# Reworked kernel tail: last down-projection product split in two, RMS epsilon folded into the square root, final stores shared between two DMA queues

A Trainium2 kernel in raw Bass, reviewed for correctness before it was run.

## The reference

~~~python
import math
import jax, jax.numpy as jnp
from jax import lax
import numpy as np
D_MODEL = 2048
BATCH = 1
SEQ = 256
DEPTH = 1
N_MEM = 256
D_MIX = D_MODEL
RET_WIDTH = D_MIX // 2
LRU_WIDTH = D_MIX - RET_WIDTH
RET_HEADS = 4
RET_HEAD_DIM = RET_WIDTH // RET_HEADS
RET_CHUNK = 128
ROPE_BASE = 10000.0
LRU_BLOCKS = 8
LRU_BLOCK_DIM = LRU_WIDTH // LRU_BLOCKS
LRU_CONV = 4
LRU_C = 8.0
XA_HEADS = 4
XA_HEAD_DIM = D_MODEL // XA_HEADS
D_FF = 5632
FFN_CONV = 3
EPS = 1e-6
IN_COLS = 4 * RET_WIDTH + 2 * LRU_WIDTH
kernel_name = 'hymba_retention_rglru_block'
def rms_norm(x, g):
    xf = x.astype(jnp.float32)
    y = xf * lax.rsqrt(jnp.mean(xf * xf, axis=-1, keepdims=True) + EPS)
    return (y * g.astype(jnp.float32)).astype(x.dtype)
def causal_dwconv(x, w, b):
    K, C = w.shape
    y = lax.conv_general_dilated(x, w[:, None, :].astype(x.dtype), window_strides=(1,),
                                 padding=((K - 1, 0),), dimension_numbers=('NWC', 'WIO', 'NWC'),
                                 feature_group_count=C)
    return y + b.astype(x.dtype)
def rotary(t, pos):
    half = t.shape[-1] // 2
    inv = ROPE_BASE ** (-jnp.arange(half, dtype=jnp.float32) / half)
    ang = pos.astype(jnp.float32)[..., None] * inv
    cos = jnp.cos(ang)[:, :, None, :]
    sin = jnp.sin(ang)[:, :, None, :]
    t1, t2 = t[..., :half], t[..., half:]
    return jnp.concatenate([t1 * cos - t2 * sin, t1 * sin + t2 * cos], axis=-1)
def retention(q, k, v):
    B, S, H, Dk = q.shape
    Dv = v.shape[-1]
    C = RET_CHUNK
    N = S // C
    log_g = jnp.log(1.0 - 2.0 ** (-5.0 - jnp.arange(H, dtype=jnp.float32)))
    idx = jnp.arange(C, dtype=jnp.float32)
    diff = idx[:, None] - idx[None, :]
    intra = jnp.where(diff >= 0, jnp.exp(log_g[:, None, None] * jnp.maximum(diff, 0.0)), 0.0)
    q_dec = jnp.exp(log_g[:, None] * (idx + 1.0))[None, :, :, None]
    k_dec = jnp.exp(log_g[:, None] * (C - 1.0 - idx))[None, :, :, None]
    chunk_dec = jnp.exp(log_g * C)[None, :, None, None]
    def to_chunks(t):
        return t.reshape(B, N, C, H, t.shape[-1]).transpose(1, 0, 3, 2, 4)
    def step(state, qkv):
        qc, kc, vc = qkv
        s = jnp.einsum('bhid,bhjd->bhij', qc, kc) * intra
        inner = jnp.einsum('bhij,bhje->bhie', s, vc)
        cross = jnp.einsum('bhid,bhde->bhie', qc * q_dec, state)
        state = state * chunk_dec + jnp.einsum('bhjd,bhje->bhde', kc * k_dec, vc)
        return state, inner + cross
    state0 = jnp.zeros((B, H, Dk, Dv), jnp.float32)
    _, out = lax.scan(step, state0, (to_chunks(q), to_chunks(k), to_chunks(v)))
    return out.transpose(1, 0, 3, 2, 4).reshape(B, S, H, Dv)
def rg_lru(u, w_a, b_a, w_x, b_x, lam):
    B, S, W = u.shape
    uf = u.astype(jnp.float32)
    ub = uf.reshape(B, S, LRU_BLOCKS, LRU_BLOCK_DIM)
    r = jax.nn.sigmoid(jnp.einsum('bsnc,ncd->bsnd', ub, w_a.astype(jnp.float32)) + b_a.astype(jnp.float32)).reshape(B, S, W)
    i = jax.nn.sigmoid(jnp.einsum('bsnc,ncd->bsnd', ub, w_x.astype(jnp.float32)) + b_x.astype(jnp.float32)).reshape(B, S, W)
    log_a = LRU_C * r * jax.nn.log_sigmoid(lam.astype(jnp.float32))
    a = jnp.exp(log_a)
    b = jnp.sqrt(-jnp.expm1(2.0 * log_a)) * (i * uf)
    def combine(lhs, rhs):
        a1, b1 = lhs
        a2, b2 = rhs
        return a1 * a2, a2 * b1 + b2
    _, h = lax.associative_scan(combine, (a, b), axis=1)
    return h.astype(u.dtype)
def hybrid_mixer(xn, pos, w_in, ret_g, conv_w, conv_b, w_a, b_a, w_x, b_x, lam, w_out):
    B, S, _ = xn.shape
    h = xn @ w_in
    R, L = RET_WIDTH, LRU_WIDTH
    q, k, v, g, u, y = jnp.split(h, [R, 2 * R, 3 * R, 4 * R, 4 * R + L], axis=-1)
    shp = (B, S, RET_HEADS, RET_HEAD_DIM)
    rq = rotary(q.reshape(shp).astype(jnp.float32), pos)
    rk = rotary(k.reshape(shp).astype(jnp.float32), pos) * (RET_HEAD_DIM ** -0.5)
    rv = v.reshape(shp).astype(jnp.float32)
    ret = retention(rq, rk, rv)
    ret = ret * lax.rsqrt(jnp.mean(ret * ret, axis=-1, keepdims=True) + EPS)
    ret = (ret.reshape(B, S, R) * ret_g.astype(jnp.float32) * jax.nn.silu(g.astype(jnp.float32))).astype(xn.dtype)
    uc = causal_dwconv(u, conv_w, conv_b)
    lru = rg_lru(uc, w_a, b_a, w_x, b_x, lam) * jax.nn.gelu(y)
    return jnp.concatenate([ret, lru], axis=-1) @ w_out
def cross_attend(xn, memn, wq, wk, wv, wo):
    B, S, _ = xn.shape
    M = memn.shape[1]
    q = (xn @ wq).reshape(B, S, XA_HEADS, XA_HEAD_DIM)
    k = (memn @ wk).reshape(B, M, XA_HEADS, XA_HEAD_DIM)
    v = (memn @ wv).reshape(B, M, XA_HEADS, XA_HEAD_DIM)
    scores = jnp.einsum('bshd,bmhd->bhsm', q, k).astype(jnp.float32) * (XA_HEAD_DIM ** -0.5)
    p = jax.nn.softmax(scores, axis=-1).astype(v.dtype)
    o = jnp.einsum('bhsm,bmhd->bshd', p, v).reshape(B, S, XA_HEADS * XA_HEAD_DIM)
    return o @ wo
def conv_ffn(xn, w_up, conv_w, conv_b, w_down):
    h = causal_dwconv(xn @ w_up, conv_w, conv_b)
    a, b = jnp.split(h, 2, axis=-1)
    return (jax.nn.silu(a) * b) @ w_down
def setup_inputs(seed: int = 0) -> dict:
    key = jax.random.key(seed)
    ks = jax.random.split(key, 28)
    f32 = jnp.float32
    def nrm(k, shape, fan_in):
        return jax.random.normal(k, shape, f32) * (fan_in ** -0.5)
    def gain(k, shape):
        return 1.0 + 0.02 * jax.random.normal(k, shape, f32)
    def bias(k, shape):
        return 0.01 * jax.random.normal(k, shape, f32)
    x = jax.random.normal(ks[0], (BATCH, SEQ, D_MODEL), f32)
    mem = jax.random.normal(ks[1], (BATCH, N_MEM, D_MODEL), f32)
    offset = jax.random.randint(ks[2], (BATCH, 1), 0, 4096, dtype=jnp.int32)
    positions = (offset + jnp.arange(SEQ, dtype=jnp.int32)[None, :]).astype(jnp.int32)
    u = jax.random.uniform(ks[12], (DEPTH, LRU_WIDTH), f32, minval=0.9, maxval=0.999)
    a0 = u ** (1.0 / LRU_C)
    rg_lambda = jnp.log(a0) - jnp.log1p(-a0)
    return {
        'x': x,
        'mem': mem,
        'positions': positions,
        'norm1_g': gain(ks[3], (DEPTH, D_MODEL)),
        'w_in': nrm(ks[4], (DEPTH, D_MODEL, IN_COLS), D_MODEL),
        'ret_g': gain(ks[5], (DEPTH, RET_WIDTH)),
        'rg_conv_w': nrm(ks[6], (DEPTH, LRU_CONV, LRU_WIDTH), LRU_CONV),
        'rg_conv_b': bias(ks[7], (DEPTH, LRU_WIDTH)),
        'rg_wa': nrm(ks[8], (DEPTH, LRU_BLOCKS, LRU_BLOCK_DIM, LRU_BLOCK_DIM), LRU_BLOCK_DIM),
        'rg_ba': bias(ks[9], (DEPTH, LRU_BLOCKS, LRU_BLOCK_DIM)),
        'rg_wx': nrm(ks[10], (DEPTH, LRU_BLOCKS, LRU_BLOCK_DIM, LRU_BLOCK_DIM), LRU_BLOCK_DIM),
        'rg_bx': bias(ks[11], (DEPTH, LRU_BLOCKS, LRU_BLOCK_DIM)),
        'rg_lambda': rg_lambda,
        'w_out': nrm(ks[13], (DEPTH, D_MIX, D_MODEL), D_MIX),
        'norm2_g': gain(ks[14], (DEPTH, D_MODEL)),
        'norm_mem_g': gain(ks[15], (DEPTH, D_MODEL)),
        'xa_wq': nrm(ks[16], (DEPTH, D_MODEL, D_MODEL), D_MODEL),
        'xa_wk': nrm(ks[17], (DEPTH, D_MODEL, D_MODEL), D_MODEL),
        'xa_wv': nrm(ks[18], (DEPTH, D_MODEL, D_MODEL), D_MODEL),
        'xa_wo': nrm(ks[19], (DEPTH, D_MODEL, D_MODEL), D_MODEL),
        'norm3_g': gain(ks[20], (DEPTH, D_MODEL)),
        'ffn_w_up': nrm(ks[21], (DEPTH, D_MODEL, 2 * D_FF), D_MODEL),
        'ffn_conv_w': nrm(ks[22], (DEPTH, FFN_CONV, 2 * D_FF), FFN_CONV),
        'ffn_conv_b': bias(ks[23], (DEPTH, 2 * D_FF)),
        'ffn_w_down': nrm(ks[24], (DEPTH, D_FF, D_MODEL), D_FF),
        'final_g': gain(ks[25], (D_MODEL,)),
    }
def reference(x, mem, positions, norm1_g, w_in, ret_g, rg_conv_w, rg_conv_b, rg_wa, rg_ba,
              rg_wx, rg_bx, rg_lambda, w_out, norm2_g, norm_mem_g, xa_wq, xa_wk, xa_wv, xa_wo,
              norm3_g, ffn_w_up, ffn_conv_w, ffn_conv_b, ffn_w_down, final_g):
    for l in range(DEPTH):
        x = x + hybrid_mixer(rms_norm(x, norm1_g[l]), positions, w_in[l], ret_g[l],
                             rg_conv_w[l], rg_conv_b[l], rg_wa[l], rg_ba[l], rg_wx[l], rg_bx[l],
                             rg_lambda[l], w_out[l])
        memn = rms_norm(mem, norm_mem_g[l])
        x = x + cross_attend(rms_norm(x, norm2_g[l]), memn, xa_wq[l], xa_wk[l], xa_wv[l], xa_wo[l])
        x = x + conv_ffn(rms_norm(x, norm3_g[l]), ffn_w_up[l], ffn_conv_w[l], ffn_conv_b[l], ffn_w_down[l])
    return rms_norm(x, final_g)
_drawn_inputs = setup_inputs
def setup_inputs(seed=0):
    import zlib
    import numpy as np
    out = dict(_drawn_inputs(seed))
    spreads = {}
    factors = {'norm1_g': 3.171,
     'ret_g': 6.429,
     'rg_conv_b': 3.195,
     'rg_ba': 8.0,
     'rg_bx': 8.0,
     'norm2_g': 8.0,
     'norm_mem_g': 8.0,
     'norm3_g': 12.353,
     'ffn_conv_b': 24.126,
     'final_g': 7.406}
    for name, (base, spread) in spreads.items():
        noise = np.random.default_rng([zlib.crc32(name.encode()), seed]).standard_normal(out[name].shape)
        drawn = base * np.exp(spread * noise) if base else spread * noise
        out[name] = __import__('jax').numpy.asarray(drawn.astype(out[name].dtype))
    for name, factor in factors.items():
        out[name] = (out[name] * factor).astype(out[name].dtype)
    return out
~~~

## The kernel before

This version passed the check below.

Parts that the change does not touch are left out, as marked.

~~~python
from contextlib import ExitStack
import numpy as np
import concourse.bass as bass
from concourse import mybir
F32 = mybir.dt.float32
F32R = mybir.dt.float32r
I32 = mybir.dt.int32
ALU = mybir.AluOpType
ACT = mybir.ActivationFunctionType
AX_X = mybir.AxisListType.X
ds = bass.ds
P = 128
D = 2048
T = 256
TT = T // P
KT = D // P
R = 1024
RH = 4
RD = R // RH
LB = 8
XH = 4
XD = D // XH
FF = 5632
EPS = 1e-6
NF = FF // P
GF = 4
NG = NF // GF
CG = 512
NCG = D // CG
C_VM, C_KM = 0, 16
C_YU = C_KM + KT
C_V = C_YU + 16
C_H = C_V + 8
C_OP = C_H + 6 * RH
C_Q = C_OP + 16
C_XO = C_Q + KT
C_F = C_XO + 16
NC = C_F + 2 * NF + NF
W_YU, W_H, W_Q = 0, 16, 40
PAN = 1024
WIDE_ORDER = ((0, 0), (0, 1), (0, 2), (1, 0), (1, 1), (1, 2), (0, 3), (1, 3))
VM_ORDER = ((0, 0), (1, 0), (0, 1), (1, 1), (0, 2), (1, 2), (0, 3), (1, 3))
WARM = 9
MEM_PIECES = ((0, 1), (1, 2), (2, 4), (4, 8), (8, 12), (12, 16))
O_GM, O_G1, O_G2, O_G3 = 0, KT, 2 * KT, 3 * KT
O_RETG = 4 * KT
O_CW = O_RETG + R // P
O_CB = O_CW + 4 * LB
O_BA, O_BX, O_LAM = O_CB + LB, O_CB + 2 * LB, O_CB + 3 * LB
O_INV = O_LAM + LB
O_FC = O_INV + 1
NCOL = O_FC + 4 * 2 * NF
# ... lines 53 to 73 left out
def build(nc, stream, cols, xin, memin, xt_in, memt_in, first_in, pos, gates, decay, ident_in, gfin_in, out):
    with ExitStack() as ctx:
        def sb(name, shape, dt=F32):
            return ctx.enter_context(nc.sbuf_tensor(name, shape, dt))
        def sem(name):
            return ctx.enter_context(nc.semaphore(name))
# ... lines 80 to 83 left out
        with ExitStack() as lent:
            lent.enter_context(nc.sbuf_tensor("mix_low", [P, 12, 2, T], F32))
            q_rows = lent.enter_context(nc.sbuf_tensor("q_rows", [P, TT, XD], F32))
            q_blocks = lent.enter_context(nc.sbuf_tensor("q_blocks", [P, 4, 4, TT, 32], F32))
# ... lines 88 to 104 left out
        with ExitStack() as early:
            gel, dmask, scrg, scr, vbuf = (early.enter_context(nc.sbuf_tensor(n, shape, F32)) for n, shape in (
# ... lines 107 to 124 left out
        Q_BANKS = (4, 0, 4, 2)
# ... lines 126 to 129 left out
        ps = ctx.enter_context(nc.psum_tensor("ps", [P, 8, 512], F32))
# ... lines 131 to 173 left out
        def q_move(i, q):
            return (tmp[q * 32:(q + 1) * 32, 0:4, :].rearrange("p j (t i b) -> p j t i b", t=TT, i=4)[:, :, :, i, :],
                    q_blocks[i * 32:(i + 1) * 32, q])
        def mem_tile(f):
            return kT[:, f, :] if f else first_mem[:, KT:]
        def two(bank):
            return bank.rearrange("p (a b) -> p a b", a=2)
        block = ctx.enter_context(nc.Block())
        @block.sync
        def _(sp):
            def load_mem(r):
                k0, k1 = MEM_PIECES[r]
                sp.dma_start(kT[:, k0:k1, :], memt_in[:, k0:k1, :]).then_inc(mem_in[r], 16)
            def load_panel(s):
                sp.dma_start(raw[:, s, :], stream[s]).then_inc(raw_landed[s], 16)
            def load_halves(s, between=None):
                sp.dma_start(raw[:, s, :CG], stream[s, :, :CG]).then_inc(half_landed[s], 16)
                if between:
                    between()
                sp.dma_start(raw[:, s, CG:], stream[s, :, CG:]).then_inc(raw_landed[s], 16)
            load_halves(0, lambda: load_mem(1))
            load_mem(2)
            load_halves(1)
            load_panel(2)
            load_panel(3)
            load_mem(3)
            with sp.Fori(1, NC // 2) as m:
                for s in range(4):
                    sp.wait_ge(lo_done, 4 * m + (s - 3))
                    sp.dma_start(raw[:, s, :], stream[4 * m + s]).then_inc(raw_landed[s], 16)
            for tt in range(TT):
                for i, n in enumerate((0, 3, 2, 1)):
                    sp.wait_ge(out_ready[i % 2], 2 * tt + (i // 2 + 1))
                    sp.dma_start(out[tt * P:(tt + 1) * P, n * CG:(n + 1) * CG],
                                 zout[:, tt, n * CG:(n + 1) * CG]).then_inc(out_sem, 16)
            sp.wait_ge(out_sem, 16 * 4 * TT)
        @block.gpsimd
        def _(pool):
            nc.gpsimd.memset(ones[:], 1.0).then_inc(ones_set, 1)
            pool.wait_ge(raw_landed[1], 16)
            pool.dma_start(ident[:], ident_in).then_inc(ident_in_s, 16)
            pool.dma_start(scr[:, 2, :].bitcast(I32), pos).then_inc(pos_in, 16)
            pool.wait_ge(lru_lo, LB)
            pool.dma_start(xres[:], xin.rearrange("(t p) d -> p t d", p=P)).then_inc(xres_in, 16)
            pool.wait_ge(sc_done, XH)
            pool.dma_start(gfin, gfin_in).then_inc(gfin_sem, 16)
        @block.tensor
        def _(pe):
            def mm(o, l, r, start, stop):
                return nc.tensor.matmul(o, l, r, start=start, stop=stop, skip_group_check=True)
            def narrow(m, pr, lhs, at={}, pairs=0):
                acc = ps[:, 4 + pr, :]
                for s in range(2):
                    pe.wait_ge(lo_done, 4 * m + (2 * pr + s + 1))
                    kk = 8 * s
                    while kk < 8 * s + 8:
                        if kk in at:
                            pairs = at[kk]() or pairs
                        ks = range(kk, kk + 2 if pairs else kk + 1)
                        pairs = max(pairs - 1, 0)
                        for k in ks:
                            mm(acc, whi[:, 2 * pr + s, (k - 8 * s) * P:(k - 8 * s + 1) * P],
                               lhs[:, k].rearrange("p a b -> p (a b)"), k == 0, False)
                        for k in ks:
                            last = mm(acc[:, :T], wlo[:, 2 * pr + s, (k - 8 * s) * P:(k - 8 * s + 1) * P],
                                      lhs[:, k, 0, :], False, k == KT - 1)
                        kk += len(ks)
                    last.then_inc(panels_used, 1)
            def wide(m, pr, lhs, kts, banks, start, stop, mid=None, before=None):
                for s in range(2):
                    if not before:
                        pe.wait_ge(lo_done, 4 * m + (2 * pr + s + 1))
                    for k in range(2):
# ... lines 247 to 252 left out
                        for tt in range(TT):
# ... lines 254 to 258 left out
                            last = mm(o, x_lo, hi, False, end)
                    last.then_inc(panels_used, 1)
                    if s == 0 and mid:
                        mid()
            def row_of():
                pe.wait_ge(diag_ready, 1)
                for tt in range(TT):
                    last = mm(bankA[:, tt * P:(tt + 1) * P], ones[:], tmp[:, 6, tt * P:(tt + 1) * P], True, True)
                last.then_inc(row_done, 1)
            def norm_tr(g):
                pe.wait_ge(stage_ready, 2 * g + 2)
                for j in range(4):
# ... lines 271 to 276 left out
                    if j % 2:
                        last.then_inc(nt_tr, 1)
            def first_use(n, kt, s, k):
                pe.wait_ge(mt_lo, kt + 1)
                if k == 0:
                    pe.wait_ge(lo_done, 2 * n + s + 1)
            def opening(g):
                for kt in range(4):
# ... lines 285 to 298 left out
                    if kt % 2:
                        last.then_inc(panels_used, 1)
            pe.wait_ge(ones_set, 1)
            for i in range(WARM):
# ... lines 303 to 315 left out
            def gates_of(n1):
                pe.wait_ge(uc_ready, n1)
                pe.wait_ge(gw_in, 16 * n1)
                mm(bankA[:, :T], gw[:, :P], scr[:, 3, :], True, True)
                mm(bankA[:, T:], gw[:, P:], scr[:, 3, :], True, True).then_inc(gates_done, 1)
            pe.wait_ge(xt_lo, KT - 2)
            narrow(C_YU // 2, 0, xT, {KT - 2: lambda: wait_for(xt_lo, KT)})
# ... lines 323 to 329 left out
            def ret_scores(h):
# ... lines 331 to 333 left out
                for e in range(2):
                    last = mm(bankA[:, T:T + P], scr[:, 2 + e, P:], scr[:, e, P:], e == 0, e == 1)
                last.then_inc(s_done, 1)
            def ret_out(h):
                pe.wait_ge(sm_ready, 2 * h + 2)
# ... lines 339 to 341 left out
                mm(bankB[:, RD:], s0[:, P:2 * P], v0, True, False)
                mm(bankB[:, RD:], s0[:, 2 * P:3 * P], v1, False, True).then_inc(r_done, 1)
            def ret_tr(h1):
                pe.wait_ge(rn_ready, 2 * h1)
                for e in range(2):
                    for it in range(TT):
                        last = nc.tensor.transpose(bankA[:, e * T + it * P:e * T + (it + 1) * P],
                                                   scr[:, 6 + it, e * P:(e + 1) * P], ident[:])
                last.then_inc(t_done, 1)
            def head(h, tail):
                m = C_H // 2 + 3 * h
# ... lines 353 to 377 left out
            def scores(h1):
                pe.wait_ge(k_ready, h1)
                pe.wait_ge(qT_ready, h1)
                for tt in range(TT):
                    o, t = bankA[:, tt * T:(tt + 1) * T], slice(tt * P, (tt + 1) * P)
                    for f in range(4):
                        mm(o, q_hi[:, f, t], k_head[:, 0, f, :], f == 0, False)
                        mm(o, q_hi[:, f, t], k_head[:, 1, f, :], False, False)
                        last = mm(o, q_lo[:, f, t], k_head[:, 0, f, :], False, f == 3)
                last.then_inc(sc_done, 1)
            def probs_tr(h1):
                pe.wait_ge(pn_ready, 2 * h1)
                for mt in range(2):
                    for tt in range(TT):
                        last = nc.tensor.transpose(bankB[:, mt * T + tt * P:mt * T + (tt + 1) * P],
                                                   scr[:, tt, mt * P:(mt + 1) * P], ident[:])
                last.then_inc(pt_done, 1)
            def attend(h1):
                pe.wait_ge(pT_ready, h1)
                pe.wait_ge(v_ready, h1)
                for j in range(4):
                    o = (bankA, bankB)[j // 2][:, j % 2 * T:(j % 2 + 1) * T]
                    for mt in range(2):
# ... lines 401 to 403 left out
                        last = mm(o, v_lo, p_head[:, 0, mt, :], False, mt == 1)
                last.then_inc(pv_done, 1)
            for h in range(XH):
                for n in range(4):
# ... lines 408 to 416 left out
            for half in range(2):
                for n, (g, kp) in enumerate(WIDE_ORDER):
# ... lines 419 to 422 left out
                        mid = lambda: attend(XH - 1)
                    elif half == 0 and 2 <= n < 5:
                        mid = lambda: (scores, probs_tr, attend)[n - 2](XH)
                    elif n == 7 and half:
                        mid = lambda: norm_tr(6)
                    wide(C_XO // 2 + 4 * half + n // 2, n % 2, mixT, range(4 * kp, 4 * kp + 4), 2 * g, kp == 0, kp == 3, mid)
            def up_wide(m, half, first=False):
                for kp in range(4):
                    n = 4 * half + kp
                    if first:
                        pe.wait_ge(nt_lo, KT + 4 * kp + 4)
                    wide(m + n // 2, n % 2, xT, range(4 * kp, 4 * kp + 4), 4 + 2 * half, kp == 0, kp == 3,
                         (lambda: norm_tr(7)) if first and kp == 0 else None)
            def down(m, g, k0=0, groups=NCG):
                pe.wait_ge(down_ready, g)
                for n in range(groups):
                    wide(m + n // 2, n % 2, mixT, range(k0, k0 + GF), 2 * (n % 2), True, True)
            up_wide(C_F // 2, 0, True)
            up_wide(C_F // 2, 1)
            with pe.Fori(1, NG - 2) as g:
                m = C_F // 2 - 2 + 6 * g
                up_wide(m, 0)
                up_wide(m, 1)
                down(m + 4, g)
            for m in (NC // 2 - 14, NC // 2 - 10):
                up_wide(m, 0)
                up_wide(m, 1)
            down(NC // 2 - 6, NG - 2)
            down(NC // 2 - 4, NG - 1, GF)
            down(NC // 2 - 2, NG, 2 * GF, 2)
            for tt in range(TT):
                for n in range(2):
                    for k in range(GF):
                        if tt == 0 and k % 2 == 0:
                            pe.wait_ge(lo_done, 2 * NC - 4 + 2 * n + k // 2 + 1)
                        w = slice(k % 2 * CG, (k % 2 + 1) * CG)
                        hi, lo = whi[:, 2 * n + k // 2, w], wlo[:, 2 * n + k // 2, w]
                        x_hi, x_lo = (mixT[:, 2 * GF + k, j, tt * P:(tt + 1) * P] for j in range(2))
                        mm(ps[:, 2 * n + tt, :], x_hi, hi, k == 0, False)
                        mm(ps[:, 2 * n + tt, :], x_hi, lo, False, False)
                        last = mm(ps[:, 2 * n + tt, :], x_lo, hi, False, k == GF - 1)
                    last.then_inc(fin_prod, 1)
        @block.scalar
        def _(act):
            ch = Chain(act, chain_a)
            A = nc.scalar.activation
            def split(m, pr, s):
                act.wait_ge(raw_landed[2 * pr + s], 16 * m + 32)
                act.wait_ge(panels_used, 4 * m + (2 * pr + s + 1))
                A(whi[:, 2 * pr + s, :], raw[:, 2 * pr + s, :], ACT.Copy).then_inc(hi_done, 1)
            def step(m, pr, do0=None, do1=None, do2=None):
                act.wait_ge(panels_used, 4 * m + (2 * pr + 2))
                if do0:
                    do0()
                split(m, pr, 0)
                if do1:
                    do1()
                split(m, pr, 1)
                if do2:
                    do2()
            def copy_hl(pr):
                A(hl[:, pr, :], ps[:, 4 + pr, T:], ACT.Copy).then_inc(hl_copied, 1)
            def sqrt_ms(n):
                act.wait_ge(ms_ready, n + 1)
                A(sm_[:, 1, :], sm_[:, 0, :], ACT.Sqrt).then_inc(rt_ready, 1)
            def hi_tiles(src, dst, gain, f0, s):
                for j in range(2):
                    A(dst[:, f0 + j, 0, :], src[:, j, :], ACT.Copy,
                      scale=par[:, ds(f0 + (gain + j), 1)]).then_inc(s, 1)
            act.dma_start(first_mem, first_in).then_inc(mem_in[0], 16)
            act.dma_start(par[:, :O_FC], cols[:, :O_FC]).then_inc(par_in, 16)
            act.wait_ge(ones_set, 1)
            ch.link(A(lg[:, 1, :], ones[:, :LB], ACT.Copy))
            def mem_hi(r):
                act.wait_ge(mem_in[r], 16)
                for f in range(*MEM_PIECES[r]):
                    A(mixT[:, f, 0, :], mem_tile(f), ACT.Copy, scale=first_mem[:, f:f + 1]).then_inc(mt_hi, 1)
            def first_half(s, half):
                act.wait_ge((half_landed, raw_landed)[half][s], 16)
                w = slice(half * CG, (half + 1) * CG)
                A(whi[:, s, w], raw[:, s, w], ACT.Copy).then_inc((half_hi, hi_done)[half], 1)
            def first(s):
                act.wait_ge(raw_landed[s], 16)
                A(whi[:, s, :], raw[:, s, :], ACT.Copy).then_inc(hi_done, 1)
            mem_hi(0)
            first_half(0, 0)
# ... lines 509 to 520 left out
            def squares_done(n):
                A(sm_[:, 2, :], ssum[:, :, 0], ACT.Copy).then_inc(ss_done, 1)
                sqrt_ms(n)
            def load_rows(rows, src, tt, landed):
# ... lines 525 to 531 left out
            def lam_exp():
                act.wait_ge(lam_e0, 1)
                A(lg[:, 1, :], lg[:, 0, :], ACT.Exp, scale=-1.0).then_inc(lam_e1, 1)
            def sines():
                act.wait_ge(trig_r, 1)
                A(tmp[:, 4, :], tmp[:, 3, :], ACT.Sin).then_inc(trig_s, 1)
                A(tmp[:, 5, :], tmp[:, 3, :], ACT.Sin, scale=0.5).then_inc(trig_s, 1)
            side = {0: lambda: load_mem(4), 1: lambda: load_mem(5), 2: lambda: mem_hi(4), 3: lam_exp,
                    4: lambda: mem_hi(5), (8, 2): load_taps, 12: sines}
# ... lines 541 to 548 left out
            def load_x(i):
                if i:
                    act.wait_ge(xt_lo, 2 * i)
                act.dma_start(xstage, xt_in[:, 2 * i:2 * i + 2, :]).then_inc(x_in, 16)
            def x_hi(i):
                act.wait_ge(x_in, 16 * i + 16)
                hi_tiles(xstage, xT, O_G1, 2 * i, xt_hi)
            def keep_keys(g):
                for tt in range(TT):
                    A(km_rows[:, tt, :], ps[:, (4, 2, 4, 0)[g] + tt, :], ACT.Copy, scale=rcol[:, 0, tt:tt + 1]).then_inc(km_kept, 1)
            def move_keys(g, i):
                act.wait_ge(km_turned, 2 * g + 2)
# ... lines 561 to 581 left out
            with act.Fori(0, LB) as n:
# ... lines 583 to 586 left out
                def u1():
                    act.wait_ge(un_ready, n + 1)
                    A(scr[:, 3, :], scr[:, 2, :], ACT.Identity, scale=par[:, ds(4 * n + (O_CW + 3), 1)],
                      bias=par[:, ds(n + O_CB, 1)]).then_inc(uc0_done, 1)
                def y1():
                    act.wait_ge(gates_done, n + 1)
                    ch.link(A(scr[:, 4, :], bankA[:, :T], ACT.Tanh, scale=0.5, bias=halves[:, ds(n, 1)]))
                    A(scr[:, 5, :], bankA[:, T:], ACT.Tanh, scale=0.5, bias=halves[:, ds(n + LB, 1)]).then_inc(i_ready, 1)
                    ch.mark(A(lru_t[:, n, :], scr[:, 4, :], ACT.Tanh, scale=cs[:, ds(n, 1)], bias=cs[:, ds(n, 1)]))
                def y2():
# ... lines 597 to 602 left out
            def lru_root(n):
                if not isinstance(n, int) or n > 0:
                    act.wait_ge(lru_h, n)
                A(tmp[:, 4, :], lru_t[:, n, :], ACT.Sqrt, scale=-1.0).then_inc(lru_s, 1)
            def lru_part(n):
                act.wait_ge(lru_h, n + 1)
                A(mixT[:, LB + n, 0, :], tmp[:, 5, :], ACT.Copy).then_inc(lru_hi, 1)
            ch.wait()
            for n in range(8):
# ... lines 612 to 616 left out
            def silus(h1):
                act.wait_ge(g_ready, 2 * h1)
                for e in range(2):
                    A(scrg[:, 2 + e, :], scrg[:, e, :], ACT.Tanh, scale=0.5).then_inc(sg_done, 1)
            def ret_parts(h1):
                act.wait_ge(ret_o, 2 * h1)
                for e in range(2):
                    A(mixT[:, 2 * (h1 - 1) + e, 0, :], scr[:, 6 + e, :], ACT.Copy).then_inc(ret_hi, 1)
            def ret_squares(h):
                act.wait_ge(r_done, h + 1)
                for it in range(TT):
                    if it:
                        act.wait_ge(ssr_done, 2 * h + 1)
                    A(tmp[:, 6, :], bankB[:, it * RD:(it + 1) * RD], ACT.Square,
                      accum_out=sm_[:, 4, it:it + 1]).then_inc(ssr_done, 1)
            def ret_root(h):
                act.wait_ge(msr_ready, h + 1)
                A(sm_[:, 6, :], sm_[:, 5, :], ACT.Sqrt).then_inc(rtr_ready, 1)
            def head(h, tail):
                m, n = C_H // 2 + 3 * h, LB // 2 + h
# ... lines 637 to 645 left out
            def stage_squares(g):
                act.wait_ge(stage_ready, 2 * g + 2)
                for tt in range(TT):
                    if g + tt:
                        act.wait_ge(stage_squared, 2 * g + tt)
                    A(junk[:], stage(g, tt), ACT.Square, accum_out=ssum[:, tt, g % 4:g % 4 + 1]).then_inc(stage_squared, 1)
            def norm_hi(g, gain):
                for b in range(2):
# ... lines 654 to 681 left out
            def exps(h):
                act.wait_ge(nb_ready, h + 1)
                for tt in range(TT):
                    A(scr[:, tt, :], bankA[:, tt * T:(tt + 1) * T], ACT.Exp, scale=sm_[:, 4, tt:tt + 1],
                      bias=sm_[:, 6, tt:tt + 1], accum_out=sm_[:, 7, tt:tt + 1]).then_inc(p_ready, 1)
            def take_values(h1):
                A(v_heads[:, 0], vm[:, :, ds(XD * h1 - XD, XD)], ACT.Copy).then_inc(v_hi_done, 1)
# ... lines 689 to 693 left out
            def keep_query(h):
                for tt in range(TT):
                    A(q_rows[:, tt, :], ps[:, Q_BANKS[h] + tt, :], ACT.Copy).then_inc(q_kept, 1)
            def move_query(h, i):
                act.wait_ge(q_turned, 2 * h + 2)
# ... lines 699 to 704 left out
            def out_parts(h1):
                act.wait_ge(pv_done, h1)
                for b in range(2):
                    A(mixT[:, ds(4 * h1 + (2 * b - 4), 2), 0, :], two((bankA, bankB)[b]), ACT.Copy).then_inc(ot_hi, 1)
            def scaled_exps(h):
                exps(h - 1)
# ... lines 711 to 725 left out
            def keep_rows(half):
                for tt in range(TT):
                    A(rows_of[:, tt, :], ps[:, 4 + 2 * half + tt, :], ACT.Copy,
                      scale=rcol[:, 3, tt:tt + 1]).then_inc(rows_kept, 1)
            def move_blocks(g, half, i):
                act.wait_ge(blocks_turned, 4 * g + (2 * half + 2))
# ... lines 732 to 734 left out
            def set_taps(g, half, k0):
                act.wait_ge(blocks_moved, 32 * g + (16 * half + 16))
                for k in (k0, k0 + 1):
                    c = 4 * (8 * g + (2 * k + half)) + O_FC
                    A(conv[half][:, k, :], turned[half][:, k, :], ACT.Identity, scale=par[:, ds(c + 2, 1)],
                      bias=par[:, ds(c + 3, 1)]).then_inc(tap_set, 1)
            def silu4(g):
                act.wait_ge(gate_taps, 4 * g + 4)
                A(conv[0], conv[0], ACT.Silu).then_inc(gate_silu, 1)
            def hidden_hi(g, k0=0):
                act.wait_ge(hid4_ready, g + 1)
                A(mixT[:, k0:k0 + GF, 0, :], conv[1], ACT.Copy).then_inc(hid4_hi, 1)
            def ffn_pass(m, g, tail=None, downs=True, k0=0):
                def at(n, do0=None, do1=None, do2=None):
# ... lines 749 to 755 left out
                    at(0, None, None, (lambda: hidden_hi(g - 1)) if short else None)
                    at(1)
                    at(2)
                at(3, lambda: keep_rows(0))
                at(4, None, lambda: move_blocks(g, 0, 0), lambda: move_blocks(g, 0, 1))
                at(5, (lambda: hidden_hi(g - 1, k0)) if full else None,
                   lambda: move_blocks(g, 0, 2), lambda: move_blocks(g, 0, 3))
                at(6, lambda: set_taps(g, 0, 0), lambda: set_taps(g, 0, 2))
                at(7, lambda: keep_rows(1))
                if downs:
                    at(8, None, lambda: move_blocks(g, 1, 0), lambda: move_blocks(g, 1, 1))
                    at(9, None, lambda: move_blocks(g, 1, 2), lambda: move_blocks(g, 1, 3))
                    at(10, lambda: set_taps(g, 1, 0), lambda: set_taps(g, 1, 2), lambda: silu4(g))
                    at(11)
            act.wait_ge(fpar_in, 16)
            act.wait_ge(tok_scale, 1)
            ffn_pass(C_F // 2, 0, None, False)
            ffn_pass(C_F // 2 + 4, 1, "full")
            with act.Fori(2, NG - 2) as g:
                ffn_pass(C_F // 2 - 2 + 6 * g, g, "short")
            ffn_pass(NC // 2 - 14, NG - 2, "short", False)
            ffn_pass(NC // 2 - 10, NG - 1, "full", True, GF)
            for n in range(NCG):
                step(NC // 2 - 4 + n // 2, n % 2, None, None, None if n else lambda: hidden_hi(NG - 1, 2 * GF))
            def squares(n, tt, done):
                act.wait_ge(fin_added, 2 * NCG * (NG - 1) + done + 1)
                if done:
                    act.wait_ge(ss_done, 2 + done)
                A(junk[:], xres[:, tt, n * CG:(n + 1) * CG], ACT.Square,
                  accum_out=ssum[:, tt, n:n + 1]).then_inc(ss_done, 1)
            for n in range(2):
                step(NC // 2 - 2, n, None, None, lambda: [squares(n, tt, 2 * n + tt) for tt in range(TT)])
            ch.link(A(sm_[:, 7, :], sm_[:, 4, :], ACT.Sqrt))
            for tt in range(TT):
                for n in (2, 3):
                    squares(n, tt, 2 + 2 * tt + n)
                act.wait_ge(ms_ready, 5 + tt)
                A(sm_[:, 1, tt:tt + 1], sm_[:, 0, tt:tt + 1], ACT.Sqrt).then_inc(rt_ready, 1)
                act.wait_ge(fin_rms, tt + 1)
                for n in (3, 1):
                    z = zout[:, tt, n * CG:(n + 1) * CG]
                    A(z, z, ACT.Copy, scale=rcol[:, 4, tt:tt + 1]).then_inc(out_ready[1], 1)
        @block.vector
        def _(dve):
            V = nc.vector
            ch = Chain(dve, chain_v)
            def split(m, pr, s):
                dve.wait_ge(hi_done, 4 * m + (2 * pr + s + 5))
                V.tensor_tensor(wlo[:, 2 * pr + s, :], raw[:, 2 * pr + s, :], f32(whi[:, 2 * pr + s, :]),
                                ALU.subtract).then_inc(lo_done, 1)
            def step(m, pr, do0=None, do1=None, do2=None):
                dve.wait_ge(panels_used, 4 * m + (2 * pr + 2))
                if do0:
                    do0()
                split(m, pr, 0)
                if do1:
                    do1()
                split(m, pr, 1)
                if do2:
                    do2()
            def narrow_sum(w, pr, dst):
                dve.wait_ge(hl_copied, w + 1)
                return V.tensor_tensor(dst, ps[:, 4 + pr, :T], hl[:, pr, :], ALU.add)
            def lo_tiles(src, dst, gain, f0, s):
                for j in range(2):
                    V.scalar_tensor_tensor(out=dst[:, f0 + j, 1, :], in0=src[:, j, :],
                                           scalar=par[:, ds(f0 + (gain + j), 1)], in1=f32(dst[:, f0 + j, 0, :]),
                                           op0=ALU.mult, op1=ALU.subtract).then_inc(s, 1)
            def mean_of(src):
                V.tensor_scalar(sm_[:, 0, :], src, 1.0 / D, EPS, ALU.mult, ALU.add).then_inc(ms_ready, 1)
            def inv_root(n):
                dve.wait_ge(rt_ready, n + 1)
                ch.link(V.reciprocal(rcol[:, n, :], sm_[:, 1, :]))
            def diag_of(n):
                for tt in range(TT):
                    last = V.tensor_scalar(tmp[:, 6, tt * P:(tt + 1) * P], ident[:], rcol[:, n, tt:tt + 1], None, ALU.mult)
                last.then_inc(diag_ready, 1)
            def read_row():
                dve.wait_ge(row_done, 1)
                V.tensor_copy(row[:], bankA[:, :T]).then_inc(row_read, 1)
                dve.wait_ge(row_read, 1)
            def mem_lo(r):
                for f in range(*MEM_PIECES[r]):
                    dve.wait_ge(mt_hi, f + 1)
                    V.scalar_tensor_tensor(out=mixT[:, f, 1, :], in0=mem_tile(f), scalar=first_mem[:, f:f + 1],
                                           in1=f32(mixT[:, f, 0, :]), op0=ALU.mult, op1=ALU.subtract).then_inc(mt_lo, 1)
            def first_half(s, half):
                dve.wait_ge((half_hi, hi_done)[half], s + 1)
# ... lines 844 to 846 left out
            def first(s):
                dve.wait_ge(hi_done, s + 1)
                V.tensor_tensor(wlo[:, s, :], raw[:, s, :], f32(whi[:, s, :]), ALU.subtract).then_inc(lo_done, 1)
            mem_lo(0)
            first_half(0, 0)
# ... lines 852 to 860 left out
            def rms(n):
                dve.wait_ge(ss_done, n + 1)
                mean_of(sm_[:, 2, :])
                inv_root(n)
# ... lines 865 to 867 left out
            def abs_lambda():
                lam = par[:, O_LAM:O_LAM + LB]
                ch.link(V.tensor_scalar(lg[:, 2, :], lam, -1.0, None, ALU.mult))
                V.tensor_tensor(lg[:, 0, :], lam, lg[:, 2, :], ALU.max).then_inc(lam_e0, 1)
            def log_sigmoid():
                lam = par[:, O_LAM:O_LAM + LB]
# ... lines 874 to 884 left out
            def log_sigmoid_end():
# ... lines 886 to 891 left out
                V.tensor_scalar(halves[:, 2 * LB:], par[:, O_RETG:O_RETG + LB], 0.5, None, ALU.mult)
                V.tensor_tensor(cs[:], lg[:, 3, :], lg[:, 2, :], ALU.subtract).then_inc(halves_set, 1)
                dve.wait_ge(halves_set, 1)
            def angles():
# ... lines 896 to 911 left out
            TWO_PI = two_pi_parts()
            ROUND = 1.5 * 2.0 ** 23
            PI_IN = float(np.nextafter(np.float32(np.pi), np.float32(0)))
# ... lines 915 to 921 left out
            for n in range(16):
                g = {6: 0, 7: 1, 14: 2, 15: 3}.get(n)
                step(n // 2, n % 2, None if g is None else lambda: vm_out(g), side.get(n), side.get((n, 2)))
            def x_lo(i):
                dve.wait_ge(xt_hi, 2 * i + 2)
                lo_tiles(xstage, xT, O_G1, 2 * i, xt_lo)
# ... lines 928 to 1091 left out
            def softmax_max(h):
                dve.wait_ge(sc_done, h + 1)
                ch.link(V.tensor_reduce(sm_[:, 2, :], two(bankA), AX_X, ALU.max))
                V.tensor_tensor(sm_[:, 6, :], sm_[:, 2, :], sm_[:, 5, :], ALU.mult).then_inc(nb_ready, 1)
            def softmax_norm(h):
                dve.wait_ge(p_ready, 2 * h + 2)
                ch.link(V.reciprocal(sm_[:, 3, :], sm_[:, 7, :]))
                for tt in range(TT):
                    V.tensor_scalar(scr[:, tt, :], scr[:, tt, :], sm_[:, 3, tt:tt + 1], None, ALU.mult).then_inc(pn_ready, 1)
            def values_lo(h1):
                dve.wait_ge(v_hi_done, h1)
# ... lines 1103 to 1144 left out
            mean_of(sm_[:, 3, :])
            dve.wait_ge(rt_ready, 4)
            V.reciprocal(rcol[:, 3, :], sm_[:, 1, :]).then_inc(tok_scale, 1)
            def turn(g, half):
                dve.wait_ge(rows_kept, 4 * g + (2 * half + 2))
# ... lines 1150 to 1187 left out
                at(7, None, lambda: turn(g, 1), lambda: taps4(g, 0, 2))
                if downs:
                    at(8, lambda: add_down(0), lambda: taps4(g, 0, 3))
                    at(9, lambda: add_down(1))
                    at(10, lambda: add_down(2), lambda: taps4(g, 1, 0), lambda: taps4(g, 1, 1))
                    at(11, lambda: add_down(3), lambda: taps4(g, 1, 2), lambda: taps4(g, 1, 3))
            def add_down(n):
                for tt in range(TT):
                    x = xres[:, tt, n * CG:(n + 1) * CG]
                    V.tensor_tensor(x, ps[:, 2 * (n % 2) + tt, :], x, ALU.add).then_inc(fin_added, 1)
            ffn_pass(C_F // 2, 0, None, False)
            ffn_pass(C_F // 2 + 4, 1, "full")
            ch.enter(0, 12, 2)
            with dve.Fori(2, NG - 2) as g:
                ch.reg = g
                ffn_pass(C_F // 2 - 2 + 6 * g, g, "short")
            ch.leave(NG - 2)
            ffn_pass(NC // 2 - 14, NG - 2, "short", False)
            ffn_pass(NC // 2 - 10, NG - 1, "full", True, GF)
            for n in range(NCG):
                step(NC // 2 - 4 + n // 2, n % 2, lambda: add_down(n),
                     (lambda: hidden(NG - 1), lambda: hidden_lo(NG - 1, 2 * GF), None, None)[n])
            dve.wait_ge(gfin_sem, 16)
            def times_gain(cg, tiles, done):
                dve.wait_ge(fin_added, 2 * NCG * (NG - 1) + done)
                for tt in tiles:
                    ins = V.tensor_tensor(zout[:, tt, cg], xres[:, tt, cg], gfin[:, cg], ALU.mult)
                ch.mark(ins)
            for n in range(2):
                step(NC // 2 - 2, n, lambda: add_down(n))
            times_gain(slice(0, R), range(TT), 4)
            for tt in range(TT):
                for n in (2, 3):
                    dve.wait_ge(fin_prod, 2 * tt + n - 1)
                    x = xres[:, tt, n * CG:(n + 1) * CG]
                    V.tensor_tensor(x, ps[:, 2 * (n % 2) + tt, :], x, ALU.add).then_inc(fin_added, 1)
                times_gain(slice(3 * CG, D), (tt,), 6 + 2 * tt)
                dve.wait_ge(ss_done, 8 + 2 * tt)
                ch.link(V.tensor_reduce(sm_[:, 3, tt:tt + 1], ssum[:, tt, 0:4], AX_X, ALU.add))
                V.tensor_scalar(sm_[:, 0, tt:tt + 1], sm_[:, 3, tt:tt + 1], 1.0 / D, EPS,
                                ALU.mult, ALU.add).then_inc(ms_ready, 1)
                dve.wait_ge(rt_ready, 5 + tt)
                V.reciprocal(rcol[:, 4, tt:tt + 1], sm_[:, 1, tt:tt + 1]).then_inc(fin_rms, 1)
                dve.wait_ge(fin_rms, tt + 1)
                third = slice(2 * CG, 3 * CG)
                V.tensor_scalar(zout[:, tt, :CG], zout[:, tt, :CG], rcol[:, 4, tt:tt + 1], None,
                                ALU.mult).then_inc(out_ready[0], 1)
                V.scalar_tensor_tensor(out=zout[:, tt, third], in0=xres[:, tt, third], scalar=rcol[:, 4, tt:tt + 1],
                                       in1=gfin[:, third], op0=ALU.mult, op1=ALU.mult).then_inc(out_ready[0], 1)
def two_pi_parts():
    rest, parts = 2 * np.pi, []
    for _ in range(3):
        e = 2.0 ** (np.floor(np.log2(rest)) - 7)
        p = np.floor(rest / e) * e
        parts.append(float(p))
        rest -= p
    return parts + [float(np.float32(rest))]
def first_tile(gain, memt):
    return np.ascontiguousarray(np.concatenate([gain.reshape(KT, P).T, memt[:, 0, :]], 1))
def decays():
    j, i = np.arange(P)[:, None], np.arange(T)[None, :]
    out = np.zeros((P, RH, T))
    for h in range(RH):
        g = np.log1p(-(2.0 ** (-5.0 - h)))
        out[:, h] = np.where(i >= j, np.exp(g * np.maximum(i - j, 0)), 0.0) * RD ** -0.5
    return out.astype(np.float32)
def narrow_chunks(w):
    k, n = w.shape
    return w.reshape(k // P, P, n // P, P).transpose(2, 1, 0, 3).reshape(n // P, P, k)
def wide_chunks(w):
    k, n = w.shape
# ... lines 1259 to 1290 left out
def kernel(**inputs):
# ... lines 1292 to 1309 left out
    args = {n: nc.dram_tensor("in_" + n, v.shape, mybir.dt.from_np(v.dtype), kind="ExternalInput").ap()
            for n, v in arrays.items()}
    out = nc.dram_tensor("out_x", (T, D), F32, kind="ExternalOutput").ap()
# ... lines 1313 to 1316 left out
~~~

## The change

The change shortens the serial end of the kernel. The last 512-column product of the second token tile is computed as two 256-column halves, the second in a spare PSUM bank, so that adding and squaring the first half overlaps the matmuls of the second. The mean and epsilon of the final RMS norm move into the scale and bias of the ScalarE square root, which removes one VectorE instruction and one chain wait per tile. ScalarE issues the stores of the chunks it finishes itself for the second tile, so the sync queue does not issue all of them.

~~~diff
--- before.py
+++ after.py
@@ -200,13 +200,17 @@
             with sp.Fori(1, NC // 2) as m:
                 for s in range(4):
                     sp.wait_ge(lo_done, 4 * m + (s - 3))
                     sp.dma_start(raw[:, s, :], stream[4 * m + s]).then_inc(raw_landed[s], 16)
-            for tt in range(TT):
-                for i, n in enumerate((0, 3, 2, 1)):
-                    sp.wait_ge(out_ready[i % 2], 2 * tt + (i // 2 + 1))
-                    sp.dma_start(out[tt * P:(tt + 1) * P, n * CG:(n + 1) * CG],
-                                 zout[:, tt, n * CG:(n + 1) * CG]).then_inc(out_sem, 16)
+            def store(tt, n):
+                sp.dma_start(out[tt * P:(tt + 1) * P, n * CG:(n + 1) * CG],
+                             zout[:, tt, n * CG:(n + 1) * CG]).then_inc(out_sem, 16)
+            for i, n in enumerate((0, 3, 2, 1)):
+                sp.wait_ge(out_ready[i % 2], i // 2 + 1)
+                store(0, n)
+            for i, n in enumerate((0, 2)):
+                sp.wait_ge(out_ready[0], i + 3)
+                store(1, n)
             sp.wait_ge(out_sem, 16 * 4 * TT)
         @block.gpsimd
         def _(pool):
             nc.gpsimd.memset(ones[:], 1.0).then_inc(ones_set, 1)
@@ -449,20 +453,26 @@
                 up_wide(m, 1)
             down(NC // 2 - 6, NG - 2)
             down(NC // 2 - 4, NG - 1, GF)
             down(NC // 2 - 2, NG, 2 * GF, 2)
+            def part(tt, n, k, c, width):
+                w = slice(k % 2 * CG + c, k % 2 * CG + c + width)
+                hi, lo = whi[:, 2 * n + k // 2, w], wlo[:, 2 * n + k // 2, w]
+                x_hi, x_lo = (mixT[:, 2 * GF + k, j, tt * P:(tt + 1) * P] for j in range(2))
+                o = ps[:, 4, :T] if c else ps[:, 2 * n + tt, :width]
+                mm(o, x_hi, hi, k == 0, False)
+                mm(o, x_hi, lo, False, False)
+                return mm(o, x_lo, hi, False, k == GF - 1)
             for tt in range(TT):
                 for n in range(2):
                     for k in range(GF):
                         if tt == 0 and k % 2 == 0:
                             pe.wait_ge(lo_done, 2 * NC - 4 + 2 * n + k // 2 + 1)
-                        w = slice(k % 2 * CG, (k % 2 + 1) * CG)
-                        hi, lo = whi[:, 2 * n + k // 2, w], wlo[:, 2 * n + k // 2, w]
-                        x_hi, x_lo = (mixT[:, 2 * GF + k, j, tt * P:(tt + 1) * P] for j in range(2))
-                        mm(ps[:, 2 * n + tt, :], x_hi, hi, k == 0, False)
-                        mm(ps[:, 2 * n + tt, :], x_hi, lo, False, False)
-                        last = mm(ps[:, 2 * n + tt, :], x_lo, hi, False, k == GF - 1)
+                        last = part(tt, n, k, 0, CG // (1 + tt * n))
                     last.then_inc(fin_prod, 1)
+            for k in range(GF):
+                last = part(1, 1, k, T, T)
+            last.then_inc(fin_prod, 1)
         @block.scalar
         def _(act):
             ch = Chain(act, chain_a)
             A = nc.scalar.activation
@@ -782,20 +792,33 @@
                 if done:
                     act.wait_ge(ss_done, 2 + done)
                 A(junk[:], xres[:, tt, n * CG:(n + 1) * CG], ACT.Square,
                   accum_out=ssum[:, tt, n:n + 1]).then_inc(ss_done, 1)
+            def half_squares(half):
+                act.wait_ge(fin_added, 2 * NCG * (NG - 1) + 8 + half)
+                act.wait_ge(ss_done, 9 + half)
+                A(junk[:, :T], xres[:, 1, 3 * CG + half * T:3 * CG + (half + 1) * T], ACT.Square,
+                  accum_out=ssum[:, 1, 3 + half:4 + half]).then_inc(ss_done, 1)
             for n in range(2):
                 step(NC // 2 - 2, n, None, None, lambda: [squares(n, tt, 2 * n + tt) for tt in range(TT)])
             ch.link(A(sm_[:, 7, :], sm_[:, 4, :], ACT.Sqrt))
             for tt in range(TT):
-                for n in (2, 3):
-                    squares(n, tt, 2 + 2 * tt + n)
+                squares(2, tt, 4 + 2 * tt)
+                if tt:
+                    for half in range(2):
+                        half_squares(half)
+                else:
+                    squares(3, tt, 5)
                 act.wait_ge(ms_ready, 5 + tt)
-                A(sm_[:, 1, tt:tt + 1], sm_[:, 0, tt:tt + 1], ACT.Sqrt).then_inc(rt_ready, 1)
+                A(sm_[:, 1, tt:tt + 1], sm_[:, 3, tt:tt + 1], ACT.Sqrt, scale=1.0 / D,
+                  bias=lg[:, 5, 0:1]).then_inc(rt_ready, 1)
                 act.wait_ge(fin_rms, tt + 1)
                 for n in (3, 1):
                     z = zout[:, tt, n * CG:(n + 1) * CG]
                     A(z, z, ACT.Copy, scale=rcol[:, 4, tt:tt + 1]).then_inc(out_ready[1], 1)
+                    if tt:
+                        act.wait_ge(out_ready[1], 4 if n == 1 else 3)
+                        act.dma_start(out[P:, n * CG:(n + 1) * CG], z).then_inc(out_sem, 16)
         @block.vector
         def _(dve):
             V = nc.vector
             ch = Chain(dve, chain_v)
@@ -1214,19 +1237,22 @@
                     ins = V.tensor_tensor(zout[:, tt, cg], xres[:, tt, cg], gfin[:, cg], ALU.mult)
                 ch.mark(ins)
             for n in range(2):
                 step(NC // 2 - 2, n, lambda: add_down(n))
+            V.tensor_scalar(lg[:, 5, 0:1], lg[:, 5, 0:1], 0.0, EPS, ALU.mult, ALU.add)
             times_gain(slice(0, R), range(TT), 4)
             for tt in range(TT):
-                for n in (2, 3):
-                    dve.wait_ge(fin_prod, 2 * tt + n - 1)
-                    x = xres[:, tt, n * CG:(n + 1) * CG]
-                    V.tensor_tensor(x, ps[:, 2 * (n % 2) + tt, :], x, ALU.add).then_inc(fin_added, 1)
-                times_gain(slice(3 * CG, D), (tt,), 6 + 2 * tt)
-                dve.wait_ge(ss_done, 8 + 2 * tt)
-                ch.link(V.tensor_reduce(sm_[:, 3, tt:tt + 1], ssum[:, tt, 0:4], AX_X, ALU.add))
-                V.tensor_scalar(sm_[:, 0, tt:tt + 1], sm_[:, 3, tt:tt + 1], 1.0 / D, EPS,
-                                ALU.mult, ALU.add).then_inc(ms_ready, 1)
+                widths = (CG, CG) if tt == 0 else (CG, T, T)
+                c = 2 * CG
+                for i, width in enumerate(widths):
+                    dve.wait_ge(fin_prod, 2 * tt + i + 1)
+                    x = xres[:, tt, c:c + width]
+                    bank = 4 if i == 2 else 2 * i + tt
+                    V.tensor_tensor(x, ps[:, bank, :width], x, ALU.add).then_inc(fin_added, 1)
+                    c += width
+                times_gain(slice(3 * CG, D), (tt,), 6 + 3 * tt)
+                dve.wait_ge(ss_done, 8 + 3 * tt)
+                V.tensor_reduce(sm_[:, 3, tt:tt + 1], ssum[:, tt, 0:4 + tt], AX_X, ALU.add).then_inc(ms_ready, 1)
                 dve.wait_ge(rt_ready, 5 + tt)
                 V.reciprocal(rcol[:, 4, tt:tt + 1], sm_[:, 1, tt:tt + 1]).then_inc(fin_rms, 1)
                 dve.wait_ge(fin_rms, tt + 1)
                 third = slice(2 * CG, 3 * CG)
~~~

## The check

The check is the build for the chip, then a run in the instruction-level simulator with its race detector on. The run must end, and the outputs must be finite and agree with the reference within bounds. The ways it can end:

A. it passes
B. a data race: two accesses to the same memory (SBUF, PSUM or DRAM) that nothing orders, a PSUM bank conflict among them
C. a semaphore race: a wait that different increments can meet, or an increment or clear that is not ordered with a wait and can change what the wait sees
D. deadlock or hang: instructions wait on each other for ever, whether the build finds the cycle, the simulator stops, or the run times out
E. NaN or inf turns up in an output or on the way
F. wrong values: finite, but they differ from the reference by more than the check allows
G. a read of memory that was never written or still holds another tile's data, or an access out of bounds
H. the build refuses the kernel: no space, an operand or instruction that the hardware rules do not allow, or a check of the builder such as low-precision accumulation
I. the chip stops the program with an error

## The review, before the run

Notation: F = `2 * NCG * (NG - 1)` is the `fin_added` base, which is unchanged. Before the tail, `ss_done` stands at 2, and `ms_ready` and `rt_ready` stand at 4.

**PE products and `fin_prod`.** `CG // (1 + tt * n)` gives 512 except at tt=1, n=1, where it gives 256. That call writes `ps[:, 3, :256]`. The added loop takes weight columns 256 to 511 of each k half into `ps[:, 4, :T]`. Increments: 1, 2 (tt=0), 3, 4 (tt=1), 5 (extra loop). VectorE waits on `2 * tt + i + 1`: 1, 2, then 3, 4, 5. Its banks are `2 * i + tt`, or 4 for i=2, which are 0, 2, 1, 3, 4 and match PE. The xres columns 1024/512, 1536/256 and 1792/256 tile the range exactly.

**Bank 4.** Its last users were `up_wide(m, 0)` of the final group and the ScalarE read in `keep_rows(0)`. After that read come many panel splits, and PE waits on their `lo_done`, up to 2·NC, before the extra loop. No engine touches bank 4 in the tail except PE and then VectorE after `fin_prod` 5. The first matmul has `k == 0` as start. As the Trainium skill page "PSUM — Partial Sum Buffer" explains, that clears the bank's written-bits, so old contents do not matter.

**Banks 0 to 3.** `add_down(0)` precedes `lo_done` 2NC-3 and `add_down(1)` precedes 2NC-1. PE still waits on both at tt=0. Safe.

**`fin_added`.** The two `add_down` calls give F+4, tt=0 gives F+5 and F+6, and tt=1 gives F+7, F+8 and F+9. `squares(2, 1, 6)` waits F+7 and `half_squares` waits F+8 and F+9. `times_gain` waits F+6 and F+9. All match.

**`ss_done` and `junk`.** Six squares bring it to 8, `squares(2, 1, 6)` to 9, and the halves wait 9 and 10 and end at 11. VectorE waits `8 + 3 * tt`, which is 8 and 11. Each rewrite of `junk` follows the previous increment.

**Removed chain link.** `times_gain` only marks its last instruction, and the link that used to follow is gone. The in-place scale of `zout[:, tt, :CG]` is still behind `dve.wait_ge(fin_rms, tt + 1)`. That semaphore is raised by a later VectorE instruction, so the earlier writes are covered. `diag_of`, which increments only on its last write, shows the same reliance on in-order completion. ScalarE's reads of `zout` follow the same semaphore.

**Epsilon column.** `lg[:, 5, 0:1]` is written before the `tensor_reduce` that raises `ms_ready`, and ScalarE waits on `ms_ready` 5 or 6. The result is sqrt(sum/2048 + 1e-6), the same formula as before. `ms_ready` and `rt_ready` still rise once per tile.

**Stores.** SP waits `out_ready[0]` 1 to 4 and `out_ready[1]` 1 and 2. ScalarE waits for its own 3 and 4 before each DMA. Chunks (1,0) and (1,2) go by SP, (1,3) and (1,1) by ScalarE. Eight DMAs give 128, equal to `16 * 4 * TT`. Only the full total is waited for, so sharing `out_sem` across queues is harmless, consistent with the skill page "DMA: Bandwidth & Descriptors".

**Deadlock.** Once `lo_done` has reached 2·NC, PE needs nothing from the tail. The ScalarE and VectorE handshakes alternate `ss_done`, `ms_ready`, `rt_ready`, `fin_rms` without a cycle.

**Least trust.** Two tensors are declared in lines not shown. `ssum[:, 1, 4:5]` needs at least five columns. The old `ssum[:, tt, 0:4]` names its range explicitly, which suggests the tensor is wider than four. `lg[:, 5, 0:1]` is read and multiplied by 0.0, so it must hold finite data, and its storage must not have been lent to a later buffer. The log-sigmoid code uses several `lg` rows and probably writes this one. No shown line contradicts either assumption, but no shown line fully closes them.

Chances: A 83%, B 4%, C 1%, D 1%, E 2%, F 1%, G 3%, H 5%, I 0%.

Forecast: A

## The result

The version passed the check. It also gave the right result on a Trainium2 chip.

## An earlier try

An earlier version of this change failed with a data race:

~~~text
PsumBankConflict: PSUM bank conflict (core 0): DVE READ(ps) and the earlier PE WRITE(ps) both use PSUM bank 3, partitions 0-31, and nothing orders them: the earlier instruction is PE instruction #6883 and engine DVE is only synchronized with PE instructions through #6871. Two engines may not access one 2048-byte PSUM bank within the same 32-partition quadrant at the same time, reads included and whether or not their bytes overlap (here partitions 0-127 on PE and 0-127 on DVE): the bank is one single-ported RAM per partition and the hardware does not arbitrate. On trn2 the NEFF runs to completion and NRT reports TRAINIUM_NC_ERROR_TYPE_PSUM_COLLISION (NRT_EXEC_COMPLETED_WITH_ERR, code 1004), a colliding read can return corrupted data and a colliding Activation or DVE write is mostly dropped; measured for every pairing of a PE write, an Activation read or write and a DVE read or write in one block, clean across quadrants and across banks. Order the two with a semaphore wait, or put them on different banks. (neuron-cc's scheduler fences such pairs, in a pass concourse does not run; Tile serializes the accesses to each PSUM bank.)
[cut]
~~~

From that version to this one:

~~~diff
--- before.py
+++ after.py
@@ -452,19 +452,19 @@
                 up_wide(m, 0)
                 up_wide(m, 1)
             down(NC // 2 - 6, NG - 2)
             down(NC // 2 - 4, NG - 1, GF)
             down(NC // 2 - 2, NG, 2 * GF, 2)
             def part(tt, n, k, c, width):
                 w = slice(k % 2 * CG + c, k % 2 * CG + c + width)
                 hi, lo = whi[:, 2 * n + k // 2, w], wlo[:, 2 * n + k // 2, w]
                 x_hi, x_lo = (mixT[:, 2 * GF + k, j, tt * P:(tt + 1) * P] for j in range(2))
-                o = ps[:, 2 * n + tt, c:c + width]
+                o = ps[:, 4, :T] if c else ps[:, 2 * n + tt, :width]
                 mm(o, x_hi, hi, k == 0, False)
                 mm(o, x_hi, lo, False, False)
                 return mm(o, x_lo, hi, False, k == GF - 1)
             for tt in range(TT):
                 for n in range(2):
                     for k in range(GF):
                         if tt == 0 and k % 2 == 0:
                             pe.wait_ge(lo_done, 2 * NC - 4 + 2 * n + k // 2 + 1)
                         last = part(tt, n, k, 0, CG // (1 + tt * n))
@@ -1240,20 +1240,20 @@
                 step(NC // 2 - 2, n, lambda: add_down(n))
             V.tensor_scalar(lg[:, 5, 0:1], lg[:, 5, 0:1], 0.0, EPS, ALU.mult, ALU.add)
             times_gain(slice(0, R), range(TT), 4)
             for tt in range(TT):
                 widths = (CG, CG) if tt == 0 else (CG, T, T)
                 c = 2 * CG
                 for i, width in enumerate(widths):
                     dve.wait_ge(fin_prod, 2 * tt + i + 1)
                     x = xres[:, tt, c:c + width]
-                    b = c - 2 * CG
-                    V.tensor_tensor(x, ps[:, 2 * (b // CG) + tt, b % CG:b % CG + width], x, ALU.add).then_inc(fin_added, 1)
+                    bank = 4 if i == 2 else 2 * i + tt
+                    V.tensor_tensor(x, ps[:, bank, :width], x, ALU.add).then_inc(fin_added, 1)
                     c += width
                 times_gain(slice(3 * CG, D), (tt,), 6 + 3 * tt)
                 dve.wait_ge(ss_done, 8 + 3 * tt)
                 V.tensor_reduce(sm_[:, 3, tt:tt + 1], ssum[:, tt, 0:4 + tt], AX_X, ALU.add).then_inc(ms_ready, 1)
                 dve.wait_ge(rt_ready, 5 + tt)
                 V.reciprocal(rcol[:, 4, tt:tt + 1], sm_[:, 1, tt:tt + 1]).then_inc(fin_rms, 1)
                 dve.wait_ge(fin_rms, tt + 1)
                 third = slice(2 * CG, 3 * CG)
                 V.tensor_scalar(zout[:, tt, :CG], zout[:, tt, :CG], rcol[:, 4, tt:tt + 1], None,
~~~

## Which parts matter

Each of these was run through the same check:

- the change without its part at lines 204 to 208 (from `for tt in range(TT):`) of the kernel before: failed with a data race ("RaceCondition: Single-core race (core 0) / WRITE(out_x) without proper synchronization with prior op WRITE(out_x) that updates out_sem to 96, but this WRITE only waited on out_sem >= 0. Both are SDMA packets (numbered per (queue, engine) ring, over the whole run, in the order their producers registered them): prior is packets on HWDGE queue of Activation (qActDynamicHW) engines 0,1,2,3,4,5,6,7,8,9,10,11,12,13,14,15 (#26 on engine 0); current is packets on HWDGE queue of SP (qSPDynamicHW) engines 0,1,2,3,4,5,6,7,8,9,10,11,12,13,14,15 (#530 on engine 0): d")
- the change without its part at lines 798 to 1228 (from `@block.vector`) of the kernel before: deadlocked ("DeadlockException: Deadlock detected! / simulate(): machine quiescent with 8 timeline(s) still parked — deadlock: /   core 0 I-115: parked on SemWait { wait: SyncWait { sync_type: semaphore, id: 215, ant_name: Some("out_ready_dve"), wait_mode: sem_ge_imm, wait_value: Some(3), wait_reg: None }, receive_overhead_ns: 0 }")

## Why

**The split product and its bank.** This is the riskiest place, and the earlier try decides it. That version wrote both halves of the last product into bank 3, at `ps[:, 2 * n + tt, c:c + width]`. VectorE was released by the fourth `fin_prod` to read columns 0 to 255, and nothing ordered that read with PE's writes of columns 256 to 511.

The detector reported a conflict on "PSUM bank 3, partitions 0-31", with VectorE "only synchronized with PE instructions through #6871" and the open write at #6883. The gap of 12 equals one half: `for k in range(GF)` with GF = 4, three `mm` calls each. The columns were disjoint, but the message says the rule holds "whether or not their bytes overlap".

The passing version uses `o = ps[:, 4, :T] if c else ps[:, 2 * n + tt, :width]`, and VectorE follows with `bank = 4 if i == 2 else 2 * i + tt`. After the fourth `fin_prod`, PE writes only bank 4, and VectorE reads bank 4 only after the fifth.

**Bank 4 being free.** In the printed lines, ScalarE last reads it in `keep_rows(0)` of the final group. Later ScalarE panel splits raise `hi_done`, VectorE waits on that and raises `lo_done`, and PE waits on `lo_done` up to 2·NC at tt = 0, before the extra loop. The passing run shows no conflict there.

**Counts across the three engines.** `fin_prod` now ends at 5. `fin_added` ends nine above its base, and `ss_done` ends at 11. The run without the part at lines 798 to 1228 shows what a mismatch does. By the line numbers, that part holds the ScalarE stores and the VectorE changes.

With it out, VectorE makes four tail additions, so `fin_added` stops at base plus 8. In ScalarE's code for tt = 1, `half_squares(1)`, which waits for base plus 9, stands before the square root that raises `rt_ready`. In VectorE's code the last addition comes first, then `dve.wait_ge(rt_ready, 5 + tt)`, then the `out_ready[0]` increments.

ScalarE therefore waits for an addition that VectorE never makes, and VectorE waits for the square root behind it. SP waits for VectorE. The one parked wait printed, `out_ready_dve` at 3, fits SP's `sp.wait_ge(out_ready[0], i + 3)`. The other parked timelines are not printed.

**Stores.** SP stores four chunks for tt = 0 and chunks 0 and 2 for tt = 1. ScalarE stores chunks 3 and 1. That is eight DMAs, which meets `16 * 4 * TT` = 128.

With SP's old loop kept, SP also stored ScalarE's chunks. The run failed with a race between a write to `out_x` on the Activation queue and one on the SP queue, and "this WRITE only waited on out_sem >= 0".

ScalarE's `act.wait_ge(out_ready[1], 4 if n == 1 else 3)` keeps each DMA behind the scaling that fills its source. Leaving that wait out was not run.

**Epsilon and the dropped chain link.** The new bias column is computed in place from `lg[:, 5, 0:1]` times 0.0. A NaN in that column would stay NaN, so the finite output shows that the column held finite data. VectorE writes it before the reduce that raises `ms_ready`, and ScalarE waits on that semaphore. The `zout` products, which `times_gain` marks but no chain link now follows, lie behind the `fin_rms` wait in the same way.

**Not settled.** The declarations of `ssum` and `lg` are not visible; the pass shows that these accesses are accepted. No run isolates the epsilon change or the removed link, and no time is shown, so the gain is not measured.

## On a chip

A simulator pass leaves open how the real overlap of engines and queues behaves. The stated result closes the question of correctness for the chip run made, which gave the right output. Nothing shown gives the number of runs or the speed.

## The review in hindsight

The forecast was right. The deciding step was to place the second half: "The added loop takes weight columns 256 to 511 of each k half into `ps[:, 4, :T]`", followed by the list of bank 4's last users and the `lo_done` waits behind them. That is the point on which the earlier try failed. Of the counts it worked out, `fin_added` to F+9 is the one whose mismatch deadlocks when the part at lines 798 to 1228 is left out. In its division of the eight stores no chunk is stored twice, and chunks stored twice are what raced in the store run.

One gap is real. The paragraph on banks 0 to 3 checks only the earlier `add_down` reads. It never says that bank 3 must stay unwritten while VectorE reads its first half, which is why the second half goes to a separate bank.

The inference that `ssum[:, tt, 0:4]` "suggests the tensor is wider than four" was weak support. The review marked that place, and the `lg` row, as not fully closed. The pass shows that both accesses were accepted, though the declarations stay unseen.

## What to carry to other kernels

When a product is split so that one engine consumes the first part while PE makes the second, put the two parts in different PSUM banks and check that the earlier users of the second bank are done; disjoint columns on the same partitions of one bank still conflict, as the earlier try showed. When a product, addition or square is split, recount every semaphore downstream on all engines, since one missing increment of `fin_added` hung the run. When stores move to another queue, remove them from the old one in the same change, because two queues writing the same output raced.
